# A change to a kernel

A Trainium2 kernel in raw Bass. Each change is traced through the code before it is run; then its result is given, and at the end why.

## The inputs

From the reference program:

~~~python
D_MODEL = 2048
BATCH = 1
SEQ = 256
DEPTH = 1
HEAD_DIM = 128
N_HEADS = D_MODEL // HEAD_DIM
N_FOX_HEADS = N_HEADS // 2
N_NSA_HEADS = N_HEADS - N_FOX_HEADS
NSA_GROUP = 4
NSA_KV_HEADS = N_NSA_HEADS // NSA_GROUP
D_MIX = (N_FOX_HEADS + N_NSA_HEADS) * HEAD_DIM
CMP_BLOCK = 32
CMP_STRIDE = 16
SLC_BLOCK = 64
SLC_TOPK = 16
WINDOW = 512
Q_BLOCK = 128
D_FF = -(-8 * D_MODEL // (3 * 256)) * 256
RMS_EPS = 1e-6
NEG_INF = -1e30
FORCE_SCORE = 1e9
FOX_W = N_FOX_HEADS * HEAD_DIM
NSA_W = N_NSA_HEADS * HEAD_DIM
KV_W = NSA_KV_HEADS * HEAD_DIM
IN_SPLITS = (FOX_W, FOX_W, FOX_W, N_FOX_HEADS, NSA_W, KV_W, KV_W, KV_W, KV_W, KV_W, KV_W, 3 * N_NSA_HEADS)
IN_WIDTH = sum(IN_SPLITS)
N_ATTN_HEADS = 8
ATTN_WIDTH = N_ATTN_HEADS * HEAD_DIM
N_CONV_GROUPS = 8
CONV_CH = N_CONV_GROUPS * HEAD_DIM
MIX_WIDTH = ATTN_WIDTH + CONV_CH
IN_COLS = 3 * ATTN_WIDTH + 2 * CONV_CH
CONV_K = 31
MOBA_BLOCK = 256
MOBA_TOPK = 3
Q_CHUNK = 128
N_MOD = 6
LN_EPS = 1e-5
NEG_INF_2 = -1e30
def setup_inputs(seed=0):
    out = dict(first_inputs(seed))
    for name, value in second_inputs(seed + 1).items():
        if name != "x":
            out[name + "_2"] = value
    return out
def setup_inputs(seed=0):
    import zlib
    import numpy as np
    out = dict(_drawn_inputs(seed))
    spreads = {}
    factors = {'attn_norm': 4.545,
     'fox_q_norm': 8.0,
     'fox_k_norm': 8.0,
     'nsa_q_norm': 8.0,
     'cmp_k_norm': 8.0,
     'slc_k_norm': 8.0,
     'win_k_norm': 8.0,
     'cmp_pos_k': 28.553,
     'cmp_pos_v': 7.786,
     'ffn_norm': 3.858,
     'mix_pre_g_2': 8.0,
     'mix_post_g_2': 181.127,
     'conv_b_2': 57.04,
     'conv_ln_g_2': 171.843,
     'conv_ln_b_2': 179.377,
     'ffn_pre_g_2': 182.105,
     'ffn_post_g_2': 200.0}
    for name, (base, spread) in spreads.items():
        noise = np.random.default_rng([zlib.crc32(name.encode()), seed]).standard_normal(out[name].shape)
        drawn = base * np.exp(spread * noise) if base else spread * noise
        out[name] = __import__('jax').numpy.asarray(drawn.astype(out[name].dtype))
    for name, factor in factors.items():
        out[name] = (out[name] * factor).astype(out[name].dtype)
    return out
~~~

## The kernel

This version passes the check below. Parts that the changes do not touch are left out, as marked.

~~~python
def build_two_blocks(nc, io, out):
# ... lines 2 to 7 stand in the diff
    AX = mybir.AxisListType
    P = 128
    T, D = io["x"].shape[1], io["x"].shape[2]
    TT = T // P
    KD = D // P
    FF = io["w_gate"].shape[2]
    HD = io["fox_q_norm"].shape[1]
# ... lines 15 to 19 left out
    KPU = 2
    NU = KD // KPU
    RAW_SLOTS, SPLIT_SLOTS = 4, 4
    SCALE = HD ** -0.5
    CMP_STRIDE, CMP_BLOCK = 16, io["cmp_pos_k"].shape[1]
    N_CMP = T // CMP_STRIDE - 1
    CONV_K, CONV_CH = io["conv_w_2"].shape[1], io["conv_w_2"].shape[2]
    CONV_G = CONV_CH // P
    BIG = 1e30
# ... lines 29 to 33 left out
    def at(base, r, stride):
        return base if r is None else r * stride + base
# ... lines 36 to 59 left out
    S_IN1 = []
# ... lines 61 to 95 left out
    def ffn(tag, dst, ada_list, f, prev=None):
# ... lines 97 to 101 left out
        for g, n in enumerate(groups):
# ... lines 103 to 145 left out
            for p in range(2):
                a = [None, None]
                if al:
                    k_, c_, d_ = al.pop(0)
# ... lines 150 to 171 left out
    S_IN2 = []
# ... lines 173 to 183 left out
    for i, (n0, cons) in enumerate(IN2):
# ... lines 185 to 199 left out
        S_IN2.append(chunk("w_in_2", n0, "act", prev, conv=cv, products=prods))
# ... lines 201 to 204 left out
    S_FFN2, LAST_FFN2 = ffn("_2", "y", [None] + [("row2", 5 * D + q * CW, q * CW) for q in range(4)], 1)
    ROW_AT = {}
    for s_ in S_OUT1 + S_OUT2 + S_FFN2:
        for trip in range(s_.get("loop", 1)):
            for c_ in s_.get("body", [s_]):
                a_ = c_["ada"]
                if a_ and a_["half"] == 1:
                    ROW_AT[a_["row"] + trip] = a_["A"] + 8 * trip + 4
    assert sorted(ROW_AT) == list(range(n_row[0]))
    C_IN1 = len(S_IN1)
    LAST_C = {"in1": C_IN1, "out1": S_OUT1[-1]["C"] + 1, "ffn1": S_FFN1[-1]["C"] + 1,
              "in2": S_IN2[-1]["C"] + 1, "out2": S_OUT2[-1]["C"] + 1, "ffn2": S_FFN2[-1]["C"] + 1}
    LAST_U = {"ffn1": S_FFN1[-1]["U"] + S_FFN1[-1]["nu"], "ffn2": S_FFN2[-1]["U"] + S_FFN2[-1]["nu"], "in1": U_CMP, "out2": S_OUT2[-1]["U"] + NU, "in2": S_IN2[-1]["U"] + NU}
# ... lines 218 to 224 stand in the diff
    SQUARES += [(4, t, q) for t in range(TT) for q in range(2)]
    SQUARES += [(5, t, q) for q in range(D // CW) for t in range(TT)]
    SQ_AT = {key: n + 1 for n, key in enumerate(SQUARES)}
    TURNS = [c for _, c in IN1 if c[0] != "value"] + [c for _, c in IN2 if c[0] not in ("value", "keep_a")]
    NORMED = [c for _, c in IN1 if c[0] in ("normed", "kv")]
    consumer_of = {}
    def note(steps, last):
        for s in steps:
            for trip in range(s.get("loop", 1)):
                for c in s.get("body", [s]):
# ... lines 235 to 239 left out
    note(S_IN1, LAST1)
    note(S_OUT1, LAST_OUT1)
    note(S_FFN1, LAST_FFN1)
    note(S_IN2, LAST2)
    note(S_OUT2, LAST_OUT2)
    note(S_FFN2, LAST_FFN2)
    READ, n_free = {}, [0, 0]
    for C in range(len(consumer_of)):
# ... lines 248 to 266 left out
    with top:
# ... lines 268 to 276 left out
        x_res = sb("x_res", [P, TT, D])
# ... lines 278 to 296 left out
        ysb = sb("ysb", [P, TT, CW])
        zsb = sb("zsb", [P, TT, CW])
# ... lines 299 to 305 left out
        norm_scale = sb("norm_scale", [P, 4, KD])
        norm_shift = sb("norm_shift", [P, 4, KD])
# ... lines 308 to 320 left out
        act_hi = sb("act_hi", [P, KD, T], F32R, right, "right")
# ... lines 322 to 367 left out
        B = ExitStack()
        gate_row1 = sb("gate_row1", [P, D], F32, B)
        ada_raw = sb("ada_raw", [P, 2, KPU, CW], F32, B)
        ada_acc = sb("ada_acc", [P, CW], F32, B)
# ... lines 372 to 396 left out
        bank = [top.enter_context(nc.psum_tensor(f"bank{i}", [P, CW], F32)) for i in range(8)]
        def acc(C):
            return [bank[2 * (C % 2)], bank[2 * (C % 2) + 1]]
        TURN = [bank[4], bank[5]]
        MISC = [bank[6], bank[7]]
# ... lines 402 to 414 left out
        xn_ready_a, xn_ready_d, xn_turned, full_ready = (sem("xn_ready_a"), sem("xn_ready_d"), sem("xn_turned"),
                                                         sem("full_ready"))
        y_gated, small_folded = sem("y_gated"), sem("small_folded")
        act_hi_done, act_lo_done = sem("act_hi_done"), sem("act_lo_done")
# ... lines 419 to 426 left out
        ada_bias_loaded, ada_used, ada_summed, ada_out = (sem("ada_bias_loaded"), sem("ada_used"),
                                                          sem("ada_summed"), sem("ada_out"))
# ... lines 429 to 450 left out
        diag_made, rs_spread = sem("diag_made"), sem("rs_spread")
# ... lines 452 to 454 left out
        def wait_read(eng, C, r=None):
# ... lines 456 to 507 left out
        def _(sp):
            sp.dma_start(rows0[0:KD, :], ROWS0[0][0]).then_inc(gain_loaded, 16)
            for i, (n0, n1) in enumerate(zip(X_CUTS, X_CUTS[1:])):
# ... lines 511 to 513 left out
                if i < RAW_SLOTS:
                    sp.dma_start(raw[:, i], W["w_in"][:, KPU * i:KPU * i + KPU, 0:CW]).then_inc(raw_loaded[i], 16)
# ... lines 516 to 531 left out
            def ada_load(c, r, i):
# ... lines 533 to 540 left out
                sp.dma_start(ada_raw[:, unit % 2], W["ada_w_2"][:, k:k + KPU, bass.ds(n0, CW)]).then_inc(
# ... lines 542 to 546 left out
            def load(c, r):
                for u in range(c["nu"]):
# ... lines 549 to 554 left out
                    sp.dma_start(raw[:, R % RAW_SLOTS], W[c["w"]][:, k:k + KPU, bass.ds(n0, CW)]).then_inc(
# ... lines 556 to 572 left out
            for u in range(RAW_SLOTS):
                slot_free(c0["R"] + u, None, 0)
                sp.dma_start(raw[:, (c0["R"] + u) % RAW_SLOTS],
                             W["w_out"][:, KPU * u:KPU * u + KPU, 0:CW]).then_inc(
                    raw_loaded[(c0["R"] + u) % RAW_SLOTS], 16)
            def load_out1(c, r):
                if c is c0:
                    sp.wait_ge(scored, FOX_H)
                    for u in range(c["nu"]):
                        R = c["R"] + u
                        if u >= RAW_SLOTS:
                            slot_free(R, r, 0)
                            sp.dma_start(raw[:, R % RAW_SLOTS],
                                         W["w_out"][:, KPU * u:KPU * u + KPU, 0:CW]).then_inc(
# ... lines 587 to 601 left out
            for h in range(2):
                sp.wait_ge(x_out, h + 1)
                sp.dma_start(out[0, 0:P, h * D // 2:(h + 1) * D // 2],
                             x_res[:, 0, h * D // 2:(h + 1) * D // 2]).then_inc(out_stored, 16)
            for n, (c0, c1) in enumerate(((0, 1024), (1024, 1536), (1536, D))):
                sp.wait_ge(x_out, 3 + n)
                sp.dma_start(out[0, P:T, c0:c1], x_res[:, 1, c0:c1]).then_inc(out_stored, 16)
            sp.wait_ge(out_stored, 16 * 5)
        @block.gpsimd
        def _(pool):
            n = [0]
            def link(ins):
                n[0] += 1
                ins.then_inc(chain_p, 1)
                pool.wait_ge(chain_p, n[0])
            link(pool.memset(ident[:, :], 0.0))
            pool.affine_select(out=ident[:, :], in_=ident[:, :], pattern=[[-1, P]], compare_op=ALU.not_equal,
                               fill=1.0, base=0, channel_multiplier=1).then_inc(ident_made, 1)
# ... lines 620 to 622 left out
            pool.memset(norm_shift[:, 0:2, :], 0.0).then_inc(tables_made, 1)
            link(pool.memset(upper[:, :], 1.0))
            link(pool.affine_select(out=upper[:, :], in_=upper[:, :], pattern=[[1, P]], compare_op=ALU.is_ge,
                                    fill=0.0, base=0, channel_multiplier=-1))
            link(pool.memset(after_key[:, :], 1.0))
            link(pool.affine_select(out=after_key[:, P:T], in_=after_key[:, P:T], pattern=[[-1, P]],
                                    compare_op=ALU.is_ge, fill=0.0, base=-1, channel_multiplier=1))
            link(pool.memset(mask[:, :], 0.0))
            link(pool.affine_select(out=mask[:, :], in_=mask[:, :], pattern=[[-1, T]], compare_op=ALU.is_ge,
                                    fill=BIG, base=P, channel_multiplier=1))
# ... lines 633 to 640 left out
            base = -(CMP_BLOCK - 1)
# ... lines 642 to 646 left out
            link(pool.affine_select(out=cmp_tab[:, :, :, :], in_=cmp_tab[:, :, :, :], pattern=pat,
                                    compare_op=ALU.is_ge, fill=BIG, base=base, channel_multiplier=1))
            link(pool.memset(cmp_ok[:, :, :], 1.0))
            link(pool.affine_select(out=cmp_ok[:, :, :], in_=cmp_ok[:, :, :], pattern=[pat[0], pat[2]],
                                    compare_op=ALU.is_ge, fill=0.0, base=base, channel_multiplier=1))
# ... lines 652 to 656 left out
            for j in range(FOX_H):
                if j >= 2:
                    pool.wait_ge(scored, j - 1)
                pool.tensor_scalar(span_of(j)[:, 0, :], upper[:, :], lf[:, 5, 0, j:j + 1], None, ALU.mult)
                pool.tensor_scalar(span_of(j)[:, 1, :], upper[:, :], lf[:, 5, 1, j:j + 1], None,
                                   ALU.mult).then_inc(span_ready, 1)
            pool.wait_ge(o_lo, N_OUT_1)
            link(pool.memset(mask2[:, :], 0.0))
            link(pool.affine_select(out=mask2[:, :], in_=mask2[:, :], pattern=[[-1, T]], compare_op=ALU.is_ge,
                                    fill=BIG, base=P, channel_multiplier=1))
            link(pool.memset(quads[:, :], 0.0))
            for a in range(4):
                ins = pool.affine_select(out=quads[:, :], in_=quads[:, :], pattern=[[0, 4], [-1, 32]],
                                         compare_op=ALU.not_equal, fill=1.0, base=-32 * a, channel_multiplier=1)
# ... lines 671 to 673 left out
            def sum_row(i):
                pool.wait_ge(ada_used, 2 * ROW_AT[i])
                if i >= 1:
                    pool.wait_ge(ada_out, i)
                pool.partition_all_reduce(ada_row[:, :], ada_acc[:, :], P, bass.bass_isa.ReduceOp.add).then_inc(ada_summed, 1)
# ... lines 679 to 684 left out
            for half in range(2):
                pool.wait_ge(turn_out_a, TURNS.index(("glu", half)) + 1)
                pool.wait_ge(turn_out_d, TURNS.index(("glu", half)) + 1)
                for g in [g for g in CONV_POOL if g // 4 == half]:
                    pool.tensor_scalar(convT[:, g, :], uT[:, g, 0:T], conv_w_cols[:, g, 0:1], cols[:, 86 + g:87 + g],
                                       ALU.mult, ALU.add).then_inc(conv_pool, 1)
                    done += 1
                    pool_at[g] = done
                for n, (k, g) in enumerate(PRODUCTS):
                    if g // 4 == half:
                        pool.wait_ge(conv_prod, n + 1)
                        pool.wait_ge(conv_pool, pool_at[g])
                        pool.tensor_tensor(convT[:, g, :], convT[:, g, :], conv_tmp[:, n % N_TMP, :],
                                           ALU.add).then_inc(conv_pool, 1)
                        done += 1
# ... lines 700 to 705 stand in the diff
            pe.wait_ge(gain_loaded, 16)
            pe.transpose(MISC[0][:, 0:KD], rows0[0:KD, :], ident[0:KD, 0:KD]).then_inc(gain_turned, 1)
            def turn_params():
                pe.wait_ge(gain_ready, 1)
                pe.wait_ge(params_loaded, 16 * N_PARAM)
                pe.transpose(MISC[0][:, 0:110], rows0[0:110, :], ident[0:110, 0:110])
                pe.transpose(MISC[0][:, 128:192], rows1[:, :], ident[0:64, 0:64])
                for g in range(CONV_G):
                    ins = pe.transpose(MISC[1][:, 32 * g:32 * g + CONV_K], conv_rows[:, g * P:(g + 1) * P],
                                       ident[0:CONV_K, 0:CONV_K])
                ins.then_inc(cols_turned, 1)
            def turn_x(i):
# ... lines 718 to 722 left out
                if i >= 2:
                    pe.wait_ge(act_hi_done, i - 1)
                    pe.wait_ge(act_lo_done, i - 1)
                for c in range(KPU):
                    k = KPU * j + c
                    for t in range(TT):
                        ins = pe.transpose(TURN[i % 2][:, (c * TT + t) * P:(c * TT + t + 1) * P],
                                           x_res[:, t, k * P:(k + 1) * P], ident[:, :])
                ins.then_inc(xn_turned, 1)
            def early_gemm(c):
                turn_x(0)
                turn_x(1)
# ... lines 735 to 741 stand in the diff
                elif c is S_IN1[3]:
                    gemm(c, r, after=small_gemm)
                elif c is S_IN1[-1]:
                    gemm(c, r, after=lambda u: first_scores(0) if u == NU - 2 else None)
                else:
                    gemm(c, r)
            def out1_gemm(c, r):
                if c is S_OUT1[3]:
                    gemm(c, r, after=lambda u: turn_x(NU + u) if u < 6 else None)
                else:
                    gemm(c, r)
            def turn_raw(n, u):
# ... lines 754 to 759 stand in the diff
                        ins = pe.transpose(TURN[i % 2][:, (c * TT + t) * P:(c * TT + t + 1) * P],
                                           x_res[:, t, k * P:(k + 1) * P], ident[:, :])
                ins.then_inc(xn_turned, 1)
            def first_gemm(c, n):
                if n == 2:
# ... lines 765 to 773 stand in the diff
                        turn_raw(n, u + 2)
                gemm(c, None, lambda u: pe.wait_ge(act_hi_done, n * NU + u + 1), after)
            def small_gemm(u):
                if u == 0:
                    pe.wait_ge(ws_split, 1)
                    pe.wait_ge(cols_ready, 2)
                for kk in range(KPU):
                    k = KPU * u + kk
                    st = ws[:, k, :, :].rearrange("p s n -> p (s n)")
                    pe.matmul(MISC[0][0:2 * N_SMALL, 0:T], st, act_hi[:, k, :], start=(k == 0), stop=False)
                    ins = pe.matmul(MISC[0][0:2 * N_SMALL, 0:T], st, act_lo[:, k, :], start=False,
# ... lines 785 to 787 left out
            def small_fold():
                pe.wait_ge(small_folded, 1)
                for t in range(TT):
                    for part in range(2):
                        ins = pe.matmul(MISC[0][:, t * N_SMALL:(t + 1) * N_SMALL],
                                        ysb[0:2 * N_SMALL, 0, t * P:(t + 1) * P],
# ... lines 794 to 796 left out
            def consume(prev, C, r):
                if prev is None or prev[0] in ("value", "keep_a", "add", "gate"):
                    return
                if prev[0] == "up":
# ... lines 801 to 804 left out
                    for t in range(TT):
                        for c in range(HPC):
                            ins = pe.transpose(TURN[t][:, c * P:(c + 1) * P], zsb[:, t, c * P:(c + 1) * P], ident[:, :])
                        ins.then_inc(h_turned, 1)
                    return
                i = TURNS.index(prev)
# ... lines 811 to 818 left out
                for t in range(TT):
                    for c in range(k):
                        ins = pe.transpose(TURN[t][:, c * P:(c + 1) * P], ysb[:, t, c * P:(c + 1) * P], ident[:, :])
                ins.then_inc(turned, 1)
            def products(c, r, u, tiles):
# ... lines 824 to 830 stand in the diff
                        for t in tiles:
                            ins = pe.matmul(A_[t][:, :], a[:, k, t * P:(t + 1) * P], w[:, s, kk, :],
                                            start=(k == 0 and a is hi and w is w_hi),
                                            stop=(stop and k == KPU * nu - 1))
                    return ins
                pe.wait_ge(hi_done, at(U + 1, r, 2 * nu))
                if n is not None:
# ... lines 838 to 844 stand in the diff
                    for t in tiles:
                        h_, l_ = hi[:, k, t * P:(t + 1) * P], lo[:, k, t * P:(t + 1) * P]
                        pe.matmul(A_[t][:, :], h_, w_hi[:, s, kk, :], start=(k == 0), stop=False)
                        pe.matmul(A_[t][:, :], l_, w_hi[:, s, kk, :], start=False, stop=False)
                pe.wait_ge(lo_done, at(U + 1, r, 2 * nu))
                return part(hi, w_lo, stop=True)
            def gemm(c, r, before=lambda u: None, after=lambda u: None, units=None):
                C, nu = c["C"], c["nu"]
                by_tile = {TAIL["C"]: SPLIT_SLOTS}.get(C, 1) if C in BY_TILE else 0
                for u in units or range(nu):
                    if u == 0:
                        if c is S_OUT1[0] or c is S_OUT2[0]:
                            pe.wait_ge(reduced, 2 * (N_JOB1 if c is S_OUT1[0] else len(JOBS)))
                        if C >= 2:
                            wait_read(pe, C - 2, r)
                    if c.get("first") == "mix1":
                        pe.wait_ge(o_lo, KPU * (u + 1))
                    if c.get("first") == "mix2" and u < NU - CONV_G // KPU:
                        pe.wait_ge(o_lo, N_OUT_1 + KPU * (u + 1))
                    if c.get("first") == "mix2" and u >= NU - CONV_G // KPU:
                        pe.wait_ge(ln_lo, 1 if u < NU - CONV_G // KPU // 2 else 2)
                    if c.get("first") == "ffn":
                        pe.wait_ge(mid_lo_done, 2 * (c["pairs"] - (0 if u >= nu - 2 else 1)))
                    before(u)
                    if u < nu - by_tile:
                        products(c, r, u, range(TT)).then_inc(parts_used, 1)
                    elif u == nu - by_tile:
                        for uu in range(u, nu):
                            ins = products(c, None, uu, [0])
                        ins.then_inc(half_done, 1)
                        for uu in range(u, nu):
                            products(c, None, uu, [1]).then_inc(parts_used, 1)
                    after(u)
                    if u == min(4, nu - 4):
                        consume(c["prev"], C, r)
                    if c is S_IN1[SMALL_OUT] and u == 6:
                        small_fold()
                    if u == 2 and (c is MOD_AT or c is S_IN2[1]):
                        half = 0 if c is MOD_AT else 1
                        w_cols = N_MOD * CW // 32
                        pe.wait_ge(quads_made, 1)
                        pe.wait_ge(cmp_pT_out, 1)
                        pe.wait_ge(ada_cols, (half + 1) * N_MOD)
                        pe.matmul(MISC[0][:, 0:w_cols], quads[:, :], col_part[:, half * w_cols:(half + 1) * w_cols],
                                  start=True, stop=True).then_inc(mods_summed, 1)
# ... lines 890 to 962 left out
            def compressed(i):
                if i == 2:
                    compress(1, (0, 1))
                    pe.wait_ge(kc_n, 1)
                    pe.transpose(MISC[0][:, T:T + 64], kcn[:, :], ident[0:64, 0:64]).then_inc(kc_turned, 1)
# ... lines 968 to 1000 left out
            gemm(S_FFN1[0], None, lambda u: pe.wait_ge(act_lo_done, NU + u + 1),
# ... lines 1002 to 1013 left out
            def layer_norm(i):
# ... lines 1015 to 1020 left out
                if i in (len(JOBS), len(JOBS) + 1):
                    gemm(S_OUT2[0], None, units=[i - len(JOBS)])
# ... lines 1023 to 1025 left out
            gemm(S_OUT2[0], None, units=range(2, NU))
            run(S_OUT2[1:], pe, gemm)
            first_gemm(S_FFN2[0], 3)
            run(S_FFN2[1:], pe, gemm)
        @block.scalar
        def _(act):
            chain = [0]
            def link(ins):
                chain[0] += 1
                ins.then_inc(chain_a, 1)
                act.wait_ge(chain_a, chain[0])
            def square(i, t, q, src):
                unused = zsb[:, 0:2, :].rearrange("p a b -> p (a b)") if i == 4 else ysb[:, 0, :]
# ... lines 1039 to 1042 left out
            def root(i):
                act.wait_ge(ms_ready, i + 1)
                act.activation(std[:, i, :], mean_sq[:, i, :], ACT.Sqrt, bias=consts[:, 0:1],
                               scale=1.0 / D).then_inc(std_ready, 1)
            def last_square(prev, C, t):
# ... lines 1048 to 1054 left out
                else:
                    if t == 0:
                        act.wait_ge(last_added, 1 if dst == "x" else 2)
                    else:
                        wait_read(act, C - 1)
                    d = x_res if dst == "x" else y_acc
                    square(i, t, q, d[:, t, q * CW:(q + 1) * CW])
# ... lines 1062 to 1072 stand in the diff
                for u in range(2, NU):
                    if u + 1 < NU:
                        split(c, None, units=[u + 1])
                    norm_hi(u)
            def tile_hi(i):
                act.wait_ge(xn_turned, i + 1)
                for c in range(KPU):
                    k = KPU * (i % NU) + c
                    ins = act.activation(act_hi[:, k, :], TURN[i % 2][:, c * T:(c + 1) * T], ACT.Copy,
                                         scale=norm_scale[:, i // NU, k:k + 1])
                ins.then_inc(act_hi_done, 1)
            def load_small(part):
                o, n0, n1 = ((o_ff, 0, FOX_H), (o_gt, FOX_H, N_SMALL))[part]
# ... lines 1086 to 1094 stand in the diff
                        load_small(1)
                    if c is S_IN1[0] and u in (5, 7) or c is S_IN1[1] and u in (0, 1):
                        q = {5: 0, 7: 1, 0: 2, 1: 3}[u]
                        act.wait_ge(x_loaded[q + 1], 32)
                        square(0, 0, q, x_res[:, 0, q * CW:(q + 1) * CW])
                    if c is S_IN1[1] and u == 2:
                        root(0)
                        act.wait_ge(rstd_ready, 1)
                    if c is S_IN1[2] and u == 2:
                        act.wait_ge(small_loaded, 32)
                        act.activation(ws[:, :, 0, :], w_small[:, :, :], ACT.Copy).then_inc(ws_split_hi, 1)
                    if c is S_IN1[1] and u == 7:
                        act.wait_ge(cols_ready, 3)
                split(c, r, before, after=after)
            def out1_split(c, r):
                split(c, r, after=lambda u: tile_hi(NU + u - 4) if c is S_OUT1[3] and u >= 4 else None)
            def ffn1_split(c):
                def after(u):
                    if u < 2:
                        tile_hi(NU + u + 4)
                    if u >= 6:
                        tile_hi(NU + u)
# ... lines 1117 to 1119 left out
                split(c, None, after=after)
            def pre(prev, C, r):
# ... lines 1122 to 1125 left out
                if kind == "gate":
# ... lines 1127 to 1129 left out
                    for t in range(TT):
                        g = rstd[:, 1, t:t + 1] if q < FF // CW else 1.0
                        act.activation(ysb[:, t, :], A_[t][:, :], ACT.Silu, scale=g).then_inc(sig_ready, 1)
# ... lines 1133 to 1154 left out
                elif kind == "glu":
                    for t in range(TT):
                        act.activation(zsb[:, t, :], A_[t][:, :], ACT.Sigmoid).then_inc(glu_sig, 1)
                elif kind == "plain":
# ... lines 1159 to 1161 left out
                    for t in range(TT):
                        ins = act.activation(ysb[:, t, :], A_[t][:, :], ACT.Copy,
                                             scale=rstd[:, 0, t:t + 1] if prev[1] == "kcvc" else 1.0)
                        if t == TT - 1:
                            ins.then_inc(free, 1)
                elif kind in ("normed", "kv"):
# ... lines 1168 to 1179 left out
                    act.activation(head_std[:, :], head_ss[:, :], ACT.Sqrt, bias=consts[:, 0:1],
                                   scale=1.0 / HD).then_inc(head_std_ready, 1)
            def post(prev, C, r):
                if prev is None or prev[0] in ("value", "keep_a", "add", "gate"):
                    return
                if prev[0] == "up":
                    q = prev[1]
                    k0 = at(prev[2], r, 4)
                    for t in range(TT):
                        act.wait_ge(h_turned, at(2 * q + t + 1, r, 2))
                        act.activation(mid_hi[:, bass.ds(k0, 4), t * P:(t + 1) * P],
                                       TURN[t][:, :].rearrange("p (k t) -> p k t", t=P), ACT.Copy).then_inc(
# ... lines 1192 to 1196 left out
            def product(n):
                k, g = PRODUCTS[n]
                if n == 0 or g // 4 != PRODUCTS[n - 1][1] // 4:
                    act.wait_ge(turn_out_a, TURNS.index(("glu", g // 4)) + 1)
                    act.wait_ge(turn_out_d, TURNS.index(("glu", g // 4)) + 1)
                if n >= N_TMP:
                    act.wait_ge(conv_pool, adds_through(n - N_TMP))
                act.activation(conv_tmp[:, n % N_TMP, :], uT[:, g, k:k + T], ACT.Copy,
                               scale=conv_w_cols[:, g, k:k + 1]).then_inc(conv_prod, 1)
            def split(c, r, before=lambda u: None, units=None, after=lambda u: None):
                prods = list(c.get("products", []))
                for u in units or range(c["nu"]):
# ... lines 1209 to 1223 left out
                    if c is S_IN1[SMALL_OUT + 1] and u == 6:
                        act.wait_ge(lf_d, 1)
                        link(act.activation(lf[:, 2], lf[:, 1], ACT.Exp, scale=-1.0))
                        act.activation(lf[:, 3], lf[:, 2], ACT.Ln, bias=consts[:, 2:3]).then_inc(lf_a, 1)
                        act.activation(gate_e[:, :, :], small[:, :, FOX_H:], ACT.Exp, scale=-1.0).then_inc(gate_exp, 1)
# ... lines 1229 to 1233 left out
            def attend(j0, j1, probT, row_min, row_sum, hook=lambda i: None):
                for i in range(j0, j1 + 3):
                    if i < j1:
                        for t, c0, n in ((0, 0, P), (1, P, T)):
# ... lines 1238 to 1240 left out
                            act.activation(prob_of(i)[:, c0:c0 + n], cost_of(i)[:, c0:c0 + n], ACT.Exp,
                                           bias=row_min[:, i % 2, t:t + 1], scale=-1.0,
# ... lines 1243 to 1259 left out
            def compressed(i):
                if i == 1:
# ... lines 1262 to 1265 left out
                    act.activation(kc_ss[:, 1:2], kc_ss[:, 0:1], ACT.Sqrt, bias=consts[0:64, 0:1],
                                   scale=1.0 / HD).then_inc(kc_std, 1)
                if i == 7:
                    act.wait_ge(cmp_shift, 1)
                    act.activation(cmp_prob[:, :, :], cmp_cost[:, :, :], ACT.Exp, scale=-1.0).then_inc(cmp_exp, 1)
# ... lines 1271 to 1287 left out
            def layer_norm(i):
# ... lines 1289 to 1294 left out
                if i == len(JOBS):
                    act.wait_ge(ln_var, 1)
                    act.activation(conv_rs[:, :], MISC[1][:, 0:T], ACT.Sqrt, bias=consts[:, 1:2],
                                   scale=1.0 / CONV_CH).then_inc(ln_std, 1)
# ... lines 1299 to 1301 left out
            def conv_hi(half):
                g0, g1 = half * CONV_G // 2, (half + 1) * CONV_G // 2
                act.wait_ge(ln_y, half + 1)
                for g in range(g0, g1):
                    act.activation(convT[:, g, :], convT[:, g, :], ACT.Silu, bias=cols[:, 102 + g:103 + g],
                                   scale=cols[:, 94 + g:95 + g]).then_inc(ln_silu, 1)
# ... lines 1308 to 1316 left out
            split(S_FFN2[0], None, units=range(EARLY_HEAD))
# ... lines 1318 to 1320 left out
            for t in range(TT):
                for q in range(2):
                    act.wait_ge(x_new, 2 * t + q + 1)
                    square(4, t, q, x_res[:, t, q * D // 2:(q + 1) * D // 2])
            root(4)
            first_split(S_FFN2[0], 3)
            run(S_FFN2[1:], act, split)
            root_table()
            for t in range(TT):
                last_square(LAST_FFN2, LAST_C["ffn2"], t)
                act.wait_ge(ms_end, t + 1)
                act.activation(std[:, 5, t:t + 1], mean_sq[:, 5, t:t + 1], ACT.Sqrt, bias=consts[:, 0:1],
                               scale=1.0 / D).then_inc(std_end, 1)
        @block.vector
        def _(dve):
            chain = [0]
            def link(ins):
                chain[0] += 1
                ins.then_inc(chain_d, 1)
                dve.wait_ge(chain_d, chain[0])
# ... lines 1341 to 1343 left out
                dve.tensor_reduce(mean_sq[:, i, :], sq_sum[:, i, :, 0:n], AX.X, ALU.add).then_inc(ms_ready, 1)
                dve.wait_ge(std_ready, i + 1)
                dve.reciprocal(rstd[:, i, :], std[:, i, :]).then_inc(rstd_ready, 1)
                dve.wait_ge(rstd_ready, i + 1)
            def first_split(c, n):
                def scale(u):
                    i = n * NU + u
                    dve.wait_ge(xn_turned, i + 1)
                    dve.wait_ge(act_hi_done, i - 1)
# ... lines 1353 to 1358 stand in the diff
                    ins.then_inc(full_ready, 1)
                def low(u):
                    i = n * NU + u
                    dve.wait_ge(full_ready, i - 2 * NU + 1)
                    dve.wait_ge(act_hi_done, i + 1)
                    for cc in range(KPU):
                        k = KPU * u + cc
                        ins = dve.scalar_tensor_tensor(act_lo[:, k, :], zsb[:, i % 2, cc * T:(cc + 1) * T],
                                                       norm_shift[:, n, k:k + 1], act_hi[:, k, :].bitcast(F32),
                                                       ALU.add, ALU.subtract)
                    ins.then_inc(act_lo_done, 1)
                for t in range(TT):
# ... lines 1371 to 1378 stand in the diff
                if n == 2:
                    split(c, None, units=[1])
# ... lines 1381 to 1386 stand in the diff
                        split(c, None, units=[u + 1])
                    low(u)
            def tile_lo(i):
                dve.wait_ge(xn_turned, i + 1)
                dve.wait_ge(act_hi_done, i + 1)
                for c in range(KPU):
                    k = KPU * (i % NU) + c
                    ins = dve.scalar_tensor_tensor(act_lo[:, k, :], TURN[i % 2][:, c * T:(c + 1) * T],
                                                   norm_scale[:, i // NU, k:k + 1], act_hi[:, k, :].bitcast(F32),
                                                   ALU.mult, ALU.subtract)
                ins.then_inc(act_lo_done, 1)
            def gather(u):
                kind, blk, src = ((0, blk_k, "kc"), (1, blk_v, "vc"))[u // 4]
                g, j = u // 2 % 2, u % 2
                n = TURNS.index(("plain", "kcvc", 0)) + 1
                dve.wait_ge(turn_out_a, n)
                dve.wait_ge(turn_out_d, n)
                tok = heads[src][:, g, CMP_STRIDE * j:CMP_STRIDE * (j + N_CMP)].rearrange(
                    "p (n l) -> p l n", l=CMP_STRIDE)
                pc = pos_cols[:, kind * CMP_BLOCK + 16 * j:kind * CMP_BLOCK + 16 * j + 16]
                dve.tensor_tensor(blk[:, 16 * j:16 * j + 16, 32 * g:32 * g + N_CMP], tok,
# ... lines 1408 to 1416 stand in the diff
                        dve.wait_ge(x_loaded[q + 1], 32)
                        link(dve.tensor_tensor_reduce(zsb[:, 1, :], x_q, x_q, 1.0, 0.0, ALU.mult, ALU.add,
                                                      sq_sum[:, 0, 1, q:q + 1]))
                    if c is S_IN1[1] and u == 2:
                        mean_root(0)
                    if c is S_IN1[1] and u == 6:
                        dve.wait_ge(cols_turned, 1)
                        dve.tensor_copy(cols[:, 0:110], MISC[0][:, 0:110]).then_inc(cols_ready, 1)
                        dve.tensor_copy(pos_cols[:, :], MISC[0][:, 128:192])
                        dve.tensor_copy(conv_w_cols[:, :, 0:CONV_K],
                                        MISC[1][:, 0:32 * CONV_G].rearrange("p (g k) -> p g k", k=32)[
                                            :, :, 0:CONV_K]).then_inc(cols_ready, 1)
                        dve.wait_ge(cols_ready, 2)
                        link(dve.tensor_scalar(q_gain[:, 0:1], cols[:, 80:81], -SCALE, None, ALU.mult))
                        link(dve.tensor_scalar(q_gain[:, 1:2], cols[:, 82:83], -SCALE, None, ALU.mult))
                        dve.tensor_copy(norm_scale[:, 1, :], cols[:, KD:2 * KD]).then_inc(cols_ready, 1)
                        dve.wait_ge(cols_ready, 3)
                    if c is S_IN1[2] and u == 2:
# ... lines 1435 to 1438 left out
                    if c is S_IN1[-2]:
                        gather(u)
                    if c is S_IN1[2] and u == 4:
# ... lines 1442 to 1444 left out
                split(c, r, before, after)
            def out1_split(c, r):
                split(c, r, after=lambda u: tile_lo(NU + u - 4) if c is S_OUT1[3] and u >= 4 else None)
            def ffn1_split(c):
                def after(u):
                    if u < 2:
                        tile_lo(NU + u + 4)
                    if u >= 6:
                        tile_lo(NU + u)
# ... lines 1454 to 1456 left out
            def pre(prev, C, r):
# ... lines 1458 to 1474 left out
                if kind == "add":
# ... lines 1476 to 1489 left out
                    if how == "gated_sum":
                        for t in range(TT):
                            dve.wait_ge(ss_act, SQ_AT[i, t, n])
                            o = d[:, t, cols_n]
                            dve.tensor_tensor(o, o, gate_row2[:, cols_n], ALU.mult).then_inc(y_gated, 1)
# ... lines 1495 to 1513 left out
                elif kind == "glu":
                    i = TURNS.index(prev)
                    dve.wait_ge(turned, i)
                    for t in range(TT):
                        dve.wait_ge(glu_sig, 2 * prev[1] + t + 1)
                        dve.tensor_tensor(ysb[:, t, :], zsb[:, t, :], a_keep[:, t, :], ALU.mult).then_inc(glu_ready, 1)
            def post(prev, C, r):
# ... lines 1521 to 1532 left out
                dve.wait_ge(turned, TURNS.index(prev) + 1)
                keep(dve, prev, 1, lambda o, s, g: dve.tensor_scalar(o, s, g, None, ALU.mult), turn_out_d)
            conv_n, conv_at = [0], {}
            def conv_step(k, g):
                if k == 0:
                    dve.wait_ge(turn_out_a, TURNS.index(("glu", g // 4)) + 1)
                    dve.wait_ge(turn_out_d, TURNS.index(("glu", g // 4)) + 1)
# ... lines 1540 to 1552 left out
            def ada_step(c, r, i):
# ... lines 1554 to 1556 left out
                for kk in range(KPU):
                    k = a["half"] * 8 + 2 * i + kk
                    w = ada_raw[:, unit % 2, kk, :]
                    cc = c_act[:, k:k + 1]
                    if k == 0:
                        if a["kind"] == "col":
                            dve.wait_ge(ada_summed, 2)
                        elif a["row"] >= 1:
                            dve.wait_ge(ada_summed, at(a["row"], r, 1))
# ... lines 1566 to 1571 left out
                if a["kind"] == "col" and a["half"] == 1 and i == 3:
                    dve.wait_ge(ada_used, at(2 * unit + 2, r, 16))
                    dve.transpose(ada_t[:, :], ada_acc[:, :]).then_inc(ada_turned, 1)
# ... lines 1575 to 1579 left out
            def ada_keep(a, r):
                if a["kind"] == "col":
                    return
                dve.wait_ge(ada_summed, at(a["row"] + 1, r, 1))
                row = gate_row1 if a["kind"] == "row" else gate_row2
                o = row[:, bass.ds(at(a["dst"], r, CW), CW)]
                dve.tensor_tensor(o, ada_row[:, :], o, ALU.mult).then_inc(ada_out, 1)
# ... lines 1587 to 1597 left out
            def split(c, r, before=lambda u: None, after=lambda u: None, units=None):
                nu = c["nu"]
                conv = list(c.get("conv", []))
                for u in units or range(nu):
# ... lines 1602 to 1626 left out
                    if c is S_IN1[SMALL_OUT + 1] and u == 3:
                        dve.wait_ge(small_mm, 2)
                        dve.tensor_tensor(small[:, :, :], MISC[0][:, 0:TT * N_SMALL].rearrange("p (t n) -> p t n", t=TT),
                                          rstd[:, 0, :].unsqueeze(2).to_broadcast([P, TT, N_SMALL]),
                                          ALU.mult).then_inc(small_out, 1)
                    if u == 3:
                        pre(c["prev"], c["C"], r)
                    if c is S_IN1[SMALL_OUT] and u == 3:
                        dve.wait_ge(small_mm, 1)
                        dve.tensor_copy(ysb[0:2 * N_SMALL, 0, 0:T], MISC[0][0:2 * N_SMALL, 0:T]).then_inc(
                            small_folded, 1)
                    if c is S_IN1[SMALL_OUT + 1] and u == 3:
# ... lines 1639 to 1641 left out
                        dve.scalar_tensor_tensor(lf[:, 1], lf[:, 0], -1.0, lf[:, 0], ALU.mult, ALU.max).then_inc(lf_d, 1)
# ... lines 1643 to 1657 left out
            def attend(j0, j1, row_min, row_sum, row_inv, hook=lambda i: None):
                for i in range(j0, j1 + 4):
# ... lines 1660 to 1670 left out
                    if j0 < i <= j1:
# ... lines 1672 to 1678 left out
                        for t, c0, n in ((0, 0, P), (1, P, T)):
                            dve.tensor_scalar(prob_of(j)[:, c0:c0 + n], prob_of(j)[:, c0:c0 + n],
                                              row_inv[:, j % 2, t:t + 1], None, ALU.mult).then_inc(scaled, 1)
# ... lines 1682 to 1711 left out
            def gated_add():
                for t in range(TT):
                    for h in range(2):
                        cols_h = slice(h * D // 2, (h + 1) * D // 2)
                        dve.scalar_tensor_tensor(x_res[:, t, cols_h], y_acc[:, t, cols_h], rstd[:, 3, t:t + 1],
                                                 x_res[:, t, cols_h], ALU.mult, ALU.add).then_inc(x_new, 1)
                dve.wait_ge(x_new, 2 * TT)
            def gated_out(t, c0, c1):
                dve.scalar_tensor_tensor(x_res[:, t, c0:c1], y_acc[:, t, c0:c1], rstd[:, 5, t:t + 1],
                                         x_res[:, t, c0:c1], ALU.mult, ALU.add).then_inc(x_out, 1)
            dve.wait_ge(gain_turned, 1)
            dve.tensor_copy(norm_scale[:, 0, :], MISC[0][:, 0:KD]).then_inc(gain_ready, 1)
# ... lines 1724 to 1727 left out
            def compressed(i):
                early_split(S_OUT1[0], i, N_JOB1)
                if i == 2:
                    dve.wait_ge(kc_std, 1)
                    link(dve.reciprocal(kc_ss[:, 2:3], kc_ss[:, 1:2]))
                    dve.tensor_scalar(kcn[:, :], MISC[0][0:64, 0:HD], kc_ss[:, 2:3], None, ALU.mult).then_inc(kc_n, 1)
                if i == 3:
                    dve.wait_ge(kc_turned, 1)
                    dve.tensor_scalar(kcmpT[:, :], MISC[0][:, T:T + 64], cols[:, 83:84], None, ALU.mult).then_inc(
                        kc_ready, 1)
                    dve.wait_ge(cmp_used, 8)
                    dve.tensor_copy(vcn[:, :], MISC[1][0:64, 0:HD]).then_inc(vc_n, 1)
                if i == 5:
                    dve.wait_ge(vc_spread, 1)
                    dve.tensor_copy(vcmp[:, :, :], MISC[0][:, 0:NSA_G * HD].rearrange("p (g d) -> p g d", d=HD)).then_inc(
# ... lines 1743 to 1758 left out
                if i == 9:
# ... lines 1760 to 1764 left out
                    dve.tensor_tensor(cmp_prob[:, :, :], cmp_prob[:, :, :],
                                      cmp_min[:, :].unsqueeze(2).to_broadcast([P, TT * NSA_H, 32]),
                                      ALU.mult).then_inc(cmp_p, 1)
# ... lines 1768 to 1780 left out
            def layer_norm(i):
# ... lines 1782 to 1791 left out
                if i == len(JOBS) + 1:
                    dve.wait_ge(ln_d, 2)
                    for half in range(2):
                        part = convT[:, half * CONV_G // 2:(half + 1) * CONV_G // 2, :]
                        dve.tensor_tensor(part, part, conv_rs[:, :].unsqueeze(1).to_broadcast([P, CONV_G // 2, T]),
                                          ALU.mult).then_inc(ln_y, 1)
# ... lines 1798 to 1822 left out
            for t in range(TT):
                last_add(LAST_FFN2, LAST_C["ffn2"], t)
                dve.wait_ge(ss_act, SQ_AT[5, t, 3])
                dve.tensor_tensor(y_acc[:, t, q3], y_acc[:, t, q3], gate_row2[:, q3], ALU.mult).then_inc(y_gated, 1)
# ... lines 1827 to 1859 left out
~~~

## The check

Each version is built for the chip and then run in the instruction-level simulator with its race detector on. The run must end, and the outputs must be finite and agree with the reference within bounds. A version can fail by a data race, a semaphore race, a deadlock, NaN or inf, wrong values, a read of memory that it has not written, or a refusal by the build. The simulator fills memory that was never written with NaN and refuses most reads of bytes that still belong to an earlier tile.

## Change 1, to the kernel above

~~~diff
--- before.py
+++ after.py
@@ -2,6 +2,7 @@
     import concourse.bass as bass
     from concourse import mybir
     from contextlib import ExitStack
+    import itertools
     F32, F32R = mybir.dt.float32, mybir.dt.float32r
     ACT = mybir.ActivationFunctionType
     ALU = mybir.AluOpType
@@ -218,7 +219,7 @@
     TAIL = S_FFN2[-1]
     assert TAIL["ada"] is None and TAIL["first"] is None
     BY_TILE = {S_FFN1[-1]["C"]: 1, S_OUT2[-1]["C"]: 2, TAIL["C"]: 3}
-    HEADS = (S_IN2[0]["C"], S_FFN2[0]["C"])
+    HEADS = {S_IN1[0]["C"]: 0, S_IN2[0]["C"]: 2 * NU, S_FFN2[0]["C"]: 3 * NU}
     EARLY_HEAD = 3
     SQUARES = [(0, 0, q) for q in range(D // CW)]
     SQUARES += [(i, t, q) for i in (1, 2, 3) for q in range(D // CW) for t in range(TT)]
@@ -700,6 +701,9 @@
                         pool_at[g] = done
             for i in range(2, len(ROW_AT)):
                 sum_row(i)
+            pool.wait_ge(ada_summed, len(ROW_AT))
+            pool.affine_select(out=ada_acc[:, 0:P], in_=ada_acc[:, 0:P], pattern=[[-1, P]], compare_op=ALU.is_ge,
+                               fill=0.0, base=0, channel_multiplier=1)
         @block.tensor
         def _(pe):
             pe.wait_ge(ident_made, 1)
@@ -735,7 +739,7 @@
                 def after(u):
                     if u + 2 < NU:
                         turn_x(u + 2)
-                gemm(c, None, lambda u: pe.wait_ge(act_lo_done, u + 1), after)
+                gemm(c, None, lambda u: pe.wait_ge(act_hi_done, u + 1), after)
             def in1_gemm(c, r):
                 if c is S_IN1[1]:
                     gemm(c, r, after=lambda u: turn_params() if u == 2 else None)
@@ -754,6 +758,8 @@
                 i = n * NU + u
                 if u >= 2:
                     pe.wait_ge(full_ready, i - 2 * NU - 1)
+                if u in (2, 3):
+                    pe.wait_ge(act_hi_done, i - 1)
                 for c in range(KPU):
                     k = KPU * u + c
                     for t in range(TT):
@@ -765,9 +771,14 @@
                     wait_read(pe, S_FFN1[-1]["C"])
                 else:
                     pe.wait_ge(x_new, 2 * TT)
-                turn_raw(n, 0)
-                turn_raw(n, 1)
                 pe.wait_ge(diag_made, n - 1)
+                for u in range(2):
+                    for c_, t in itertools.product(range(KPU), range(TT)):
+                        k = KPU * u + c_
+                        ins = pe.matmul(TURN[u][:, (c_ * TT + t) * P:(c_ * TT + t + 1) * P],
+                                        x_res[:, t, k * P:(k + 1) * P], ysb[:, 1, t * P:(t + 1) * P], start=True,
+                                        stop=True)
+                    ins.then_inc(xn_turned, 1)
                 pe.matmul(MISC[1][:, 0:T], ones[:, :], ysb[:, 1, 0:T], start=True, stop=True).then_inc(rs_spread, 1)
                 def after(u):
                     if u + 2 < NU:
@@ -824,7 +835,7 @@
                 hi, lo = (act_hi, act_lo) if c["st"] == "act" else (mid_hi, mid_lo)
                 A_, nu, U = acc(c["C"]), c["nu"], c["U"] + u
                 s = U % SPLIT_SLOTS
-                n = HEADS.index(c["C"]) + 2 if c["C"] in HEADS else None
+                n = HEADS.get(c["C"])
                 def part(a, w, stop=False):
                     for kk in range(KPU):
                         k = KPU * u + kk
@@ -838,7 +849,7 @@
                     part(hi, w_hi)
                     pe.wait_ge(lo_done, U + 1)
                     part(hi, w_lo)
-                    pe.wait_ge(act_lo_done, n * NU + u + 1)
+                    pe.wait_ge(act_lo_done, n + u + 1)
                     return part(lo, w_hi, stop=True)
                 for kk in range(KPU):
                     k = KPU * u + kk
@@ -1062,11 +1073,18 @@
             def first_split(c, n):
                 def norm_hi(u):
                     i = n * NU + u
-                    act.wait_ge(full_ready, i - 2 * NU + 1)
+                    if u < 2:
+                        act.wait_ge(xn_turned, i + 1)
+                    else:
+                        act.wait_ge(full_ready, i - 2 * NU + 1)
                     for cc in range(KPU):
                         k = KPU * u + cc
-                        ins = act.activation(act_hi[:, k, :], zsb[:, i % 2, cc * T:(cc + 1) * T], ACT.Identity,
-                                             bias=norm_shift[:, n, k:k + 1])
+                        if u < 2:
+                            ins = act.activation(act_hi[:, k, :], TURN[i % 2][:, cc * T:(cc + 1) * T], ACT.Identity,
+                                                 bias=norm_shift[:, n, k:k + 1], scale=norm_scale[:, n, k:k + 1])
+                        else:
+                            ins = act.activation(act_hi[:, k, :], zsb[:, i % 2, cc * T:(cc + 1) * T], ACT.Identity,
+                                                 bias=norm_shift[:, n, k:k + 1])
                     ins.then_inc(act_hi_done, 1)
                 norm_hi(0)
                 norm_hi(1)
@@ -1086,9 +1104,11 @@
                 act.dma_start(w_small[:, :, n0:n1], W["w_in"][:, :, o:o + n1 - n0]).then_inc(small_loaded, 16)
             def in1_split(c, r):
                 def before(u):
-                    if c is S_IN1[0]:
+                    if c is S_IN1[0] and u > 0:
                         tile_hi(u)
                 def after(u):
+                    if c is S_IN1[0] and u == 0:
+                        tile_hi(u)
                     if c is S_IN1[0] and u == 6:
                         load_small(0)
                     if c is S_IN1[1] and u == 5:
@@ -1353,6 +1373,11 @@
                     dve.wait_ge(act_lo_done, i - 1)
                     for cc in range(KPU):
                         k = KPU * u + cc
+                        if u < 2:
+                            ins = dve.tensor_scalar(zsb[:, i % 2, cc * T:(cc + 1) * T],
+                                                    TURN[i % 2][:, cc * T:(cc + 1) * T], norm_scale[:, n, k:k + 1],
+                                                    None, ALU.mult)
+                            continue
                         ins = dve.scalar_tensor_tensor(zsb[:, i % 2, cc * T:(cc + 1) * T],
                                                        TURN[i % 2][:, cc * T:(cc + 1) * T], norm_scale[:, n, k:k + 1],
                                                        ysb[:, 1, T:2 * T], ALU.mult, ALU.mult)
@@ -1371,8 +1396,6 @@
                     ins = dve.tensor_scalar(ysb[:, 1, t * P:(t + 1) * P], ident[:, :],
                                             rstd[:, 2 if n == 2 else 4, t:t + 1], None, ALU.mult)
                 ins.then_inc(diag_made, 1)
-                dve.wait_ge(rs_spread, n - 1)
-                link(dve.tensor_copy(ysb[:, 1, T:2 * T], MISC[1][:, 0:T]))
                 scale(0)
                 scale(1)
                 low(0)
@@ -1381,6 +1404,8 @@
                 low(1)
                 if n == 2:
                     split(c, None, units=[2])
+                dve.wait_ge(rs_spread, n - 1)
+                link(dve.tensor_copy(ysb[:, 1, T:2 * T], MISC[1][:, 0:T]))
                 for u in range(2, NU):
                     scale(u)
                     if u + 1 < NU:
@@ -1408,9 +1433,11 @@
                                   pc.unsqueeze(2).to_broadcast([P, 16, N_CMP]), ALU.add).then_inc(blk_ready, 1)
             def in1_split(c, r):
                 def before(u):
-                    if c is S_IN1[0]:
+                    if c is S_IN1[0] and u > 0:
                         tile_lo(u)
                 def after(u):
+                    if c is S_IN1[0] and u == 0:
+                        tile_lo(u)
                     if c is S_IN1[0] and u in (5, 7) or c is S_IN1[1] and u in (0, 1):
                         q = {5: 0, 7: 1, 0: 2, 1: 3}[u]
                         x_q = x_res[:, 1, q * CW:(q + 1) * CW]
~~~

### Trace

1. Hunks in order:
- `import itertools` is added.
- `HEADS` becomes a dict C → offset: 0, 16, 24 (NU = 8).
- Pool's tail gains a wait on `ada_summed` and an `affine_select` over `ada_acc[:, 0:P]`.
- `early_gemm` waits on `act_hi_done` instead of `act_lo_done`.
- `turn_raw` gains `act_hi_done >= i - 1` for u 2 and 3.
- `first_gemm` replaces two raw transposes by matmuls against the diagonal in `ysb[:, 1, 0:T]`, into TURN (banks 4, 5).
- `products` uses `HEADS.get` and `n + u + 1`.
- `norm_hi` for u < 2 reads TURN with a scale.
- ACT and DVE `in1_split` put `tile_hi(0)` and `tile_lo(0)` after split unit 0.
- DVE `scale` for u < 2 drops the `ysb` factor, and the `rs_spread` wait and copy move below `low(1)`.

2. `HEADS` and `products`. S_IN1[0] gives 0, and the test is `if n is not None`, so zero takes the head path. Offsets 2*NU and 3*NU equal the old n*NU for n = 2, 3. For in1, u = 0: hi·w_hi after `hi_done`, hi·w_lo after `lo_done >= U+1`, then lo·w_hi after `act_lo_done >= 1`. Middle u = 3 needs 4; last u = 7 needs 8. `start` is true only at k == 0 with hi and w_hi, once per bank; `stop` falls on the last lo part. S_IN1[1] then reads `act_lo` with all 8 already awaited on PE.

3. Can the in1 reorder deadlock? ACT: split 0, `tile_hi(0)`, `tile_hi(1)`, split 1. DVE: split 0, `tile_lo(0)`, `tile_lo(1)`, split 1. PE issues turn_x(0) and turn_x(1) first with no done-waits, so `xn_turned` reaches 2. PE u = 0 wants `act_hi_done` 1, `hi_done`, `lo_done`, `act_lo_done` 1, all produced without further PE work. Then turn_x(2) wants 1 and 1, and turn_x(7) wants 6 and 6, available once units through 5 are done. There is no cycle. The wait for the first gain stands in omitted lines; the moved reads now run later than before.

4. Pool tail. The `sum_row` calls total len(ROW_AT) increments, the first two in omitted lines. Each follows `ada_used >= 2*ROW_AT[i]`, so DVE's last accumulation is finished. The final wait covers the all-reduce's read. The printed tail of FFN2 ends on row2 jobs, and no later DVE use of `ada_acc` is printed. It is SBUF fp32, in place, with 128 columns of 512: legal. The result is not consumed. The `ada_summed` waits elsewhere are thresholds, and no increment is added.

5. Diagonal matmul. For u = 0, c_ = 0, t = 1: output columns 128:256 of bank 4 get x_res[:, 1, 0:128].T @ diag(rstd of tile 1), that is [feature, token] × rstd[token]. K = M = N = 128, fp32 output within one bank. Each `start=True` clears bits rather than data, as the Trainium skill's PSUM page says, so four quarters can each start. The last ones are t = 1, c_ = 1, columns 384:512. `ins` holds the last matmul of each u, giving two `xn_turned` increments as before. The diagonal is ready by `diag_made >= n - 1` (1, then 2), now placed ahead of the reads.
DVE makes the diagonal from rstd without needing these PE results, so nothing circular arises.

6. Values for u < 2. ACT: TURN·scale + shift into `act_hi`. DVE: zsb = TURN·scale, and low gives zsb + shift − act_hi. The rstd is already inside TURN, so dropping `ysb[:, 1, T:2T]` is right. For u ≥ 2, TURN is a raw transpose and the factor stays. The copy of `MISC[1]` sits directly before `scale(2)` in a `link`, so the factor is present. No printed PE work overwrites MISC[1] during the head, and the wait value n − 1 is unchanged. The diagonal half 0:T is disjoint from T:2T.

7. Does ACT now read `norm_scale[:, n]` and write `act_hi` too early? It waits on `xn_turned`, incremented after PE passed `diag_made`; DVE's table writes precede the diagonal, though their own waits are in omitted lines. PE's previous GEMM reads of `act_hi` precede these matmuls, and the trace rule that MATMULs complete in program order covers the WAR. DVE's earlier readers were awaited through `act_lo_done`, or the corresponding lo semaphores, on PE.

8. Reuse of TURN. n = 2, u = 2 (i = 18): `full_ready >= 1` covers DVE's read of bank 4, and the new `act_hi_done >= 17` covers ACT's. u = 3: 2 and 18. u = 4: only DVE reads raw TURN, `full_ready >= 3`. u = 7 needs 6. For n = 3, u = 2 (i = 26): full_ready 9, act_hi_done 25. All are closed, and both are met from `xn_turned` without PE advancing.

9. zsb reuse. `scale(2)` awaits `act_hi_done` 17 and `act_lo_done` 17. The latter covers low(0), the remaining reader of slot 0. `scale(3)` needs 18 and 18; low(1) before it waits for the first and produces the second. ACT's norm_hi(2) still waits for full_ready 3. Closed.

10. Do ACT and DVE meet in one bank? After `xn_turned` 17, ACT `norm_hi(0)` reads bank 4; DVE `scale(0)` waits for `xn_turned` 17, `act_hi_done` 15 and `act_lo_done` 15, and reads bank 4 as well. Nothing orders these two reads. The same holds for u = 1 in bank 5: DVE requires only `act_hi_done >= 16`, which does not order it against norm_hi(1). The Trainium skill's PSUM page says two engines reading one bank × quadrant at once collide on the chip. Neither access changes memory, so this is no data hazard of the RAW/WAR/WAW kind. Whether the simulator's detector reports read against read is not shown. This remains an open risk; `tile_lo` has the ordering wait that `scale` lacks.

11. Weighing. Values, counts and slot reuse close, with no cycle. The riskiest new access is ACT's read of `TURN[i % 2]`: its overwrite is closed by `pe.wait_ge(act_hi_done, i - 1)`, while its overlap with DVE's read is open. The forecast is a pass, with a bank conflict as the chief alternative.

Verdict before the run: it passes the check (chance of passing: 69 in 100).

### Result

The version failed with a data race.

~~~text
PsumBankConflict: PSUM bank conflict (core 0): DVE READ(bank4) and the earlier Activation READ(bank4) both use PSUM bank 4, partitions 0-31, and nothing orders them: the earlier instruction is Activation instruction #673 and engine DVE is only synchronized with Activation instructions through #671.
Prior Instruction I-15096 : ACT Activation out=[dt.float32r@act_hi_set+256:[[4096, 128], [1, 256]]] in=[dt.float32@bank4_set+256:[[512, 128], [1, 256]], dt.float32@norm_shift_set+33:[[64, 128], [1, 1]], dt.float32@norm_scale_set+33:[[64, 128], [1, 1]], 0] func=ActivationFunctionType.Identity  update:S[act_hi_done]++1
Current Instruction I-19381 : DVE TensorScalarPtr wait:S[act_lo_done]>=15 out=[dt.float32@zsb_set:[[1024, 128], [1, 256]]] in=[dt.float32@bank4_set:[[512, 128], [1, 256]], dt.float32@norm_scale_set+32:[[64, 128], [1, 1]]] op0=AluOpType.mult reverse0=False op1=AluOpType.bypass reverse1=False apply_transpose=False is_tensor_scalar_addr=False is_scalar_tensor_tensor=False is_tensor_tensor_scan=False negate_second_output=False 
~~~

## Trying a fix

Step 10 found this: `norm_hi(0)` is Activation #673 on bank 4, and DVE's `scale(0)` is synchronized only through #671. For u < 2, `scale` must await `act_hi_done` i + 1, as `tile_lo` does. This also covers bank 5 and n = 3.

~~~diff
--- before.py
+++ after.py
@@ -1370,5 +1370,5 @@
                     i = n * NU + u
                     dve.wait_ge(xn_turned, i + 1)
-                    dve.wait_ge(act_hi_done, i - 1)
+                    dve.wait_ge(act_hi_done, i + 1 if u < 2 else i - 1)
                     dve.wait_ge(act_lo_done, i - 1)
                     for cc in range(KPU):
~~~

Both early reads of each TURN bank become ordered, ACT first. `norm_hi(0)` and `norm_hi(1)` need `xn_turned`, not DVE's `scale`, so the stronger wait closes no cycle; units from 2 on keep the old count. No increment or space is added. The remaining risk is a second fault hidden behind this stop, in the Pool tail, the later head or an omitted line. The counts traced there close, so a pass is likely. Chance of passing: 85 in 100.

The patched version passed the check.

The run confirms that waiting for `act_hi_done` i + 1 at u < 2 clears the check; the patched version was not run on a chip. The patch cures the fault at both heads, n = 2 and n = 3. It gives up the overlap of the two engines' reads of one TURN bank, which was the fault itself. No printed line needs the same mend, and no run tested the other hunks, such as the Pool tail, alone.

## Why change 1 failed

Two unordered reads by two engines of one bank × quadrant fail the check. The Trainium skill's page "PSUM — Partial Sum Buffer" says the same of the chip: such reads raise `PSUM_COLLISION` and mostly return wrong data, so an overlap would harm a chip run. In the passing kernel ACT's `norm_hi` read `zsb` after `full_ready`, so only DVE read TURN there.

The trace in hindsight. Step 10 reached the exact pair, the bank and the wait values, then set the pair aside in its close: "Neither access changes memory, so this is no data hazard of the RAW/WAR/WAW kind." That sentence is true, but a bank conflict needs no such hazard. The step left open whether the check lets two reads pass, though the PSUM page that it cites counts reads against reads. Step 11 then forecast a pass with this unordered pair still open.

The printed code was enough to find the pair. `tile_lo` shares a TURN bank with `tile_hi` and has `dve.wait_ge(act_hi_done, i + 1)`. `scale` had `i - 1`, which was sufficient only while ACT read `zsb`; the patched version asks for i + 1 at u < 2. Step 10 even named that contrast. The reuse counts of steps 8 and 9 hold, but they order PE and DVE writes after reads, not the two reads against each other. Step 7 leaned on omitted lines for the earlier table writes, which does not affect this fault.

To carry over. When a change makes a second engine read a PSUM bank directly that only one engine read before, check that a wait orders the two reads against each other. Two unordered accesses by different engines to one bank × quadrant are already a fault, even when both are reads, so a step that finds them cannot be left open.
